# A change to a kernel

A Trainium2 kernel in Tile. Each change is traced through the code before it is run; then its result is given, and at the end why.

## The inputs

From the reference program:

~~~python
D_MODEL = 1024
BATCH = 1
SEQ = 1024
DEPTH = 1
GRID_W = 64
D_MIX = 2 * D_MODEL
SSM_HEADS = 16
SSM_HEAD_DIM = 64
D_SSM = SSM_HEADS * SSM_HEAD_DIM
SSM_GROUPS = 2
HEADS_PER_GROUP = SSM_HEADS // SSM_GROUPS
D_STATE = 128
D_CONV = 5
CHUNK = 128
CONV_DIM = D_SSM + 2 * SSM_GROUPS * D_STATE
NA_HEADS = 16
NA_HEAD_DIM = 64
D_NA = NA_HEADS * NA_HEAD_DIM
NA_MAX_ROWS = 8
NA_COLS = 16
D_FF = 4 * D_MODEL
PROJ_DIM = D_SSM + CONV_DIM + 2 * SSM_HEADS + 3 * D_NA
EPS = 1e-5
kernel_name = "hymba_ssd_natten_sqrelu_block"
_drawn_inputs = setup_inputs
def setup_inputs(seed: int = 0) -> dict:
    key = jax.random.key(seed)
    ks = jax.random.split(key, 20)
    f32 = jnp.float32
    L = DEPTH
    nrm = lambda k, shape, s: jax.random.normal(k, shape, f32) * s
    dt0 = jnp.exp(jax.random.uniform(ks[4], (L, 2, SSM_HEADS), f32, np.log(1e-3), np.log(1e-1)))
    dt_bias = dt0 + jnp.log(-jnp.expm1(-dt0))
    a_log = jnp.log(jax.random.uniform(ks[5], (L, 2, SSM_HEADS), f32, 1.0, 16.0))
    return {
        "x": jax.random.normal(ks[0], (BATCH, SEQ, D_MODEL), f32),
        "norm_mix_w": 1.0 + nrm(ks[1], (L, D_MODEL), 0.02),
        "w_in": nrm(ks[2], (L, D_MODEL, PROJ_DIM), D_MODEL ** -0.5),
        "conv_w": nrm(ks[3], (L, D_CONV, CONV_DIM), D_CONV ** -0.5),
        "conv_b": nrm(ks[6], (L, CONV_DIM), 0.02),
        "dt_bias_fwd": dt_bias[:, 0],
        "dt_bias_bwd": dt_bias[:, 1],
        "a_log_fwd": a_log[:, 0],
        "a_log_bwd": a_log[:, 1],
        "d_skip": 1.0 + nrm(ks[7], (L, SSM_HEADS), 0.02),
        "ssm_norm_w": 1.0 + nrm(ks[8], (L, D_SSM), 0.02),
        "q_norm_w": 1.0 + nrm(ks[9], (L, NA_HEAD_DIM), 0.02),
        "k_norm_w": 1.0 + nrm(ks[10], (L, NA_HEAD_DIM), 0.02),
        "rel_pos_bias": nrm(ks[11], (L, NA_HEADS, 2 * NA_MAX_ROWS - 1, 2 * NA_COLS - 1), 0.1),
        "w_out": nrm(ks[12], (L, D_MIX, D_MODEL), D_MIX ** -0.5),
        "norm_mlp_w": 1.0 + nrm(ks[13], (L, D_MODEL), 0.02),
        "w_mlp_in": nrm(ks[14], (L, D_MODEL, D_FF), D_MODEL ** -0.5),
        "w_mlp_out": nrm(ks[15], (L, D_FF, D_MODEL), D_FF ** -0.5),
    }
def setup_inputs(seed=0):
    import zlib
    import numpy as np
    out = dict(_drawn_inputs(seed))
    spreads = {}
    factors = {'norm_mix_w': 2.885,
     'conv_b': 2.881,
     'd_skip': 8.0,
     'ssm_norm_w': 5.012,
     'q_norm_w': 8.0,
     'k_norm_w': 8.0,
     'rel_pos_bias': 6.867,
     'norm_mlp_w': 3.349}
    for name, (base, spread) in spreads.items():
        noise = np.random.default_rng([zlib.crc32(name.encode()), seed]).standard_normal(out[name].shape)
        drawn = base * np.exp(spread * noise) if base else spread * noise
        out[name] = __import__('jax').numpy.asarray(drawn.astype(out[name].dtype))
    for name, factor in factors.items():
        out[name] = (out[name] * factor).astype(out[name].dtype)
    return out
~~~

## The kernel

This version passes the check below. Parts that the changes do not touch are left out, as marked.

~~~python
from contextlib import ExitStack
import numpy as np
import concourse.bass as bass
import concourse.tile as tile
from concourse import mybir
from concourse._compat import with_exitstack
F32 = mybir.dt.float32
F32R = mybir.dt.float32r
BF16 = mybir.dt.bfloat16
I32 = mybir.dt.int32
AF = mybir.ActivationFunctionType
ALU = mybir.AluOpType
PSUM = bass.MemoryType.PSUM
DRAM = bass.MemoryType.DRAM
P = 128
T = 1024
D = 1024
NT = T // P
KD = D // P
PROJ = 5664
OFF_Z, OFF_X, OFF_DT, OFF_Q, OFF_K, OFF_V = 0, 1024, 2560, 2592, 3616, 4640
DFF = 4096
EPS = 1e-5
NEG = -1.0e30
HD = 64
def shape_constants():
    i = np.arange(P)
    ident = np.eye(P, dtype=np.float32)
    tri_f = (i[:, None] <= i[None, :]).astype(np.float32)
    tri_b = (i[:, None] >= i[None, :]).astype(np.float32)
    ones = np.ones((P, P), np.float32)
    cst = np.concatenate([ident, tri_f, tri_b, ones], axis=1)
    lmask = (i[None, :] < i[:, None]).astype(np.int32)
    qi, qj = i // 8, i % 8
    r0 = np.clip(qi - 4, 0, 8)
    r = np.arange(16)
    rowok = (r[None, :] >= r0[:, None]) & (r[None, :] < r0[:, None] + 8)
    parts = []
    for blk, deltas in ((3, (-1, 0, 1)), (0, (0, 1)), (7, (-1, 0))):
        c0 = np.clip(8 * blk + qj - 8, 0, 48)
        for dl in deltas:
            c = 8 * (blk + dl) + np.arange(8)
            colok = (c[None, :] >= c0[:, None]) & (c[None, :] < c0[:, None] + 16)
            ok = rowok[:, :, None] & colok[:, None, :]
            parts.append(np.where(ok, 0.0, NEG).astype(np.float32).reshape(P, P))
    return cst, lmask, np.concatenate(parts, axis=1)
@with_exitstack
def hymba_block(
# ... lines 49 to 72 left out
):
    nc = tc.nc
    mul, add, sub = ALU.mult, ALU.add, ALU.subtract
    cp = ctx.enter_context(tc.tile_pool(name="cp", bufs=1))
    wp = ctx.enter_context(tc.tile_pool(name="wp", bufs=1))
    ps = ctx.enter_context(tc.tile_pool(name="ps", bufs=1, space=PSUM))
    dr = ctx.enter_context(tc.tile_pool(name="dr", bufs=1, space=DRAM))
    phase = {}
    def enter_phase(ph, i, mm, extra):
        phase["ps"] = ph.enter_context(
            tc.tile_pool(name=f"ps{i}", bufs=1, space=PSUM, reuse_waits="tile")
# ... lines 84 to 89 left out
        if extra:
            wx = ph.enter_context(tc.tile_pool(name=f"wx{i}", bufs=1, reuse_waits="tile"))
            phase["w"] += [wx] * extra
            phase["r"] += [wx]
    def ps_mm(name="mm"):
        return phase["ps"].tile([P, 512], F32, tag="mm", name=name, bufs=phase["mm"])
    def ps_tp(name="tp"):
        return ps.tile([P, 512], F32, tag="tp", name=name, bufs=2)
    def ps_s(name="s"):
        return ps.tile([P, 512], F32, tag="s", name=name, bufs=2)
    def ps_v(name="v"):
        return phase["ps"].tile([P, 512], F32, tag="v", name=name, bufs=phase["v"])
    q_dr = dr.tile([8, 4, HD, T], F32, name="q_dr")
    k_dr = dr.tile([2, 2, 4, P, T], F32, name="k_dr")
    v_dr = dr.tile([NT, P, 16, 2, HD], F32, name="v_dr")
    sz_dr = dr.tile([NT, P, D], F32, name="sz_dr")
    xs_dr = dr.tile([NT, P, D], F32, name="xs_dr")
    y1_dr = dr.tile([NT, P, D], F32, name="y1_dr")
    y_dr = dr.tile([NT, P, D], F32, name="y_dr")
    na_dr = dr.tile([NT, P, D], F32, name="na_dr")
    cum_dr = dr.tile([2, P, P], F32, name="cum_dr")
    t2_dr = dr.tile([16, 16, 8, 384], F32, name="t2_dr")
    t1_dr = dr.tile([16, 8, 31, 24], F32, name="t1_dr")
    ident = cp.tile([P, P], F32, name="ident")
    half = cp.tile([P, 8], F32, name="half")
    nc.gpsimd.memset(half, -0.5)
    def load_w(view, lo_eng, n=1024):
# ... lines 117 to 120 left out
        raw = rpool.tile(
            [P, 1024], F32, tag="wraw", name="wraw", bufs=phase["r"].count(rpool)
        )
        hi = pool.tile([P, 1024], F32R, tag="wh", name="wh", bufs=nb)
        lo = pool.tile([P, 1024], F32R, tag="wl", name="wl", bufs=nb)
# ... lines 126 to 128 left out
        nc.sync.dma_start(dst, view)
        nc.scalar.activation(hi[:, 0:n], raw[:, 0:n], AF.Copy)
        lo_eng.tensor_tensor(
            lo[:, 0:n], raw[:, 0:n], hi[:, 0:n].bitcast(F32), op=sub
        )
        return hi, lo
    def load_w_nat(src, r0, nk, c0, lo_eng):
        tiles = []
        for k2 in range(nk // 2):
            v = src[r0 + 256 * k2 : r0 + 256 * (k2 + 1), c0 : c0 + 512]
            tiles.append(load_w(v.rearrange("(a p) f -> p a f", p=P), lo_eng))
        def get(k):
            hi, lo = tiles[k // 2]
            s = slice((k % 2) * 512, (k % 2) * 512 + 512)
            return hi[:, s], lo[:, s]
        return get
    def load_w_col(src, c0, n, lo_eng):
        v = src[:, c0 : c0 + n]
        hi, lo = load_w(v.rearrange("(k p) f -> p k f", p=P), lo_eng, KD * n)
        def get(k):
            s = slice(k * n, (k + 1) * n)
            return hi[:, s], lo[:, s]
        return get
    def mm3(pt, ah, al, bh, bl, first, last):
        nc.tensor.matmul(pt, lhsT=ah, rhs=bh, start=first, stop=False)
        nc.tensor.matmul(pt, lhsT=ah, rhs=bl, start=False, stop=False)
        return nc.tensor.matmul(pt, lhsT=al, rhs=bh, start=False, stop=last)
    def split_from_psum(hi, lo, src, scalar=None):
        if scalar is None:
            nc.scalar.activation(hi, src, AF.Copy)
            nc.vector.tensor_tensor(lo, src, hi.bitcast(F32), op=sub)
        else:
            nc.scalar.activation(hi, src, AF.Copy, scale=scalar)
            nc.vector.scalar_tensor_tensor(
                lo, src, scalar, hi.bitcast(F32), op0=mul, op1=sub
            )
    def to_grid(dst, h):
        v = dst.rearrange("p (i b j) -> p b i j", b=8, j=8)
        return v[:, 4 * h : 4 * h + 4]
    def from_blocks(src):
        return src.rearrange("p (b i j) -> p b i j", b=4, j=8)
    def inv_rms(pool, ss, n, width, tag):
        r = pool.tile([P, width], F32, tag=tag, name=tag, bufs=2)
        nc.gpsimd.tensor_scalar(r, ss, 1.0 / n, EPS, op0=mul, op1=add)
        nc.gpsimd.tensor_tensor(r, r, half[:, 0:width], op=ALU.pow)
        return r
    def transpose_split(th, tl, t, hn):
        for g in range(2):
            pt = (ps_tp if g else ps_s)("ptn")
            for j in range(4):
                k = 4 * g + j
                nc.tensor.transpose(
                    pt[:, j * P : (j + 1) * P], hn[:, k * P : (k + 1) * P], ident
                )
            dst = (slice(None), slice(4 * g, 4 * g + 4), slice(t * P, (t + 1) * P))
            split_from_psum(th[dst], tl[dst], pt.rearrange("p (j t) -> p j t", j=4))
    with ExitStack() as ph:
        enter_phase(ph, 1, 3, 1)
        hp = ph.enter_context(tc.tile_pool(name="hp", bufs=1))
        hTh = hp.tile([P, KD, T], F32R, name="hTh")
        hTl = hp.tile([P, KD, T], F32R, name="hTl")
        sp = ph.enter_context(tc.tile_pool(name="sp", bufs=1, side="right"))
        bT = sp.tile([P, 2, T], F32, name="bT")
        cT = sp.tile([P, 2, T], F32, name="cT")
        bNh = sp.tile([P, NT, 2, P], F32R, name="bNh")
        bNl = sp.tile([P, NT, 2, P], F32R, name="bNl")
        acum = sp.tile([P, 2, NT, 16], F32, name="acum")
        c1 = sp.tile([P, 2, NT, 16], F32, name="c1")
        e1 = sp.tile([P, 2, NT, 16], F32, name="e1")
        ed = sp.tile([P, 2, NT, 16], F32, name="ed")
        wd = sp.tile([P, 2, NT, 16], F32, name="wd")
        dt = sp.tile([P, 2, NT, 16], F32, name="dt")
        rcol = cp.tile([P, NT], F32, name="rcol")
        with ExitStack() as p0:
            xp = p0.enter_context(tc.tile_pool(name="xp", bufs=2, side="right", reuse_waits="tile"))
            wb = xp.tile([P, D], F32, name="wb", bufs=1)
            ssq = xp.tile([P, NT], F32, name="ssq", bufs=1)
# ... lines 206 to 208 left out
            def sumsq(t):
                nc.scalar.activation(
                    xts[t], xts[t], AF.Square, accum_out=ssq[:, t : t + 1]
                )
            for t in range(NT):
                xt = xp.tile([P, D], F32, tag="xt", name="xt", bufs=6)
                xts.append(xt)
                hn = xp.tile([P, D], F32, tag="hn", name="hn", bufs=2)
# ... lines 217 to 242 left out
        prow = sp.tile([82, P], F32, name="prow", bufs=1)
# ... lines 244 to 251 left out
        pcol = cp.tile([P, 82], F32, name="pcol")
# ... lines 253 to 256 left out
        cst = sp.tile([P, 3, P], F32, name="cst")
        nc.sync.dma_start(cst, cst_d[:, P:].rearrange("p (a f) -> p a f", a=3))
        tri_f, tri_b, ones = (cst[:, i] for i in range(3))
        lmask = sp.tile([P, P], I32, name="lmask")
        nc.sync.dma_start(lmask, lmask_d)
        dsk = sp.tile([P, 16], F32, name="dsk")
        nc.sync.dma_start(dsk, d_skip.partition_broadcast(P)[:, 0, :])
        def proj_col(get, m, h, pt):
            for k in range(KD):
                wh, wl = get(k)
                s = (slice(None), k, slice(h * 512, (h + 1) * 512))
                mm3(pt[0:m, :], wh, wl, hTh[s], hTl[s], k == 0, k == KD - 1)
        with ExitStack() as p1:
            qp = p1.enter_context(tc.tile_pool(name="qp", bufs=2, side="right", reuse_waits="tile"))
            rrow = qp.tile([P, T], F32, name="rrow", bufs=1)
            for h in range(2):
                dg = qp.tile([P, 4, P], F32, tag="dg", name="dg", bufs=1)
# ... lines 274 to 282 left out
            def decays():
                wraw = qp.tile([P, KD, 32], F32, tag="smxr", name="wraw", bufs=1)
# ... lines 285 to 287 left out
                wdt = qp.tile([P, KD, 2, 32], F32R, tag="xn", name="wdt")
# ... lines 289 to 292 left out
                dtT = qp.tile([P, T], F32, tag="acc", name="dtT")
# ... lines 294 to 316 left out
                bias = qp.tile([P, 2, 16], F32, name="bias", bufs=1)
                nega = qp.tile([P, 2, 16], F32, name="nega", bufs=1)
# ... lines 319 to 323 left out
                def tmp(name):
                    return qp.tile(sm, F32, tag="sm" + name, name=name, bufs=1)
                def bc(a):
                    return a.unsqueeze(2).broadcast_to(sm)
# ... lines 328 to 372 left out
                cum = qp.tile([P, 256], F32, name="cum", bufs=1)
# ... lines 374 to 376 left out
            def xbc(fts):
                todo = []
                for ft in fts:
                    eng = nc.gpsimd if ft > 7 else nc.vector
                    get = early.get(ft) or load_w_col(w_in[0], OFF_X + ft * P, P, eng)
                    ub = qp.tile([P, T + 4], F32, tag="ub", name="ub")
# ... lines 383 to 397 left out
            def conv(ft, ub):
                def tap(k):
                    return pcol[:, k * 12 + ft : k * 12 + ft + 1]
                acc = qp.tile([P, T], F32, tag="acc", name="acc")
# ... lines 402 to 416 left out
                xn = qp.tile([P, NT, P], F32, tag="xn", name="xn") if ft < 8 else None
# ... lines 418 to 445 left out
            for g in range(2):
                get = load_w_nat(w_in[0], 0, KD, OFF_Z + 512 * g, nc.vector)
                for t in range(NT):
# ... lines 449 to 452 left out
                    zs = qp.tile([P, 512], F32, tag="zs", name="zs")
                    nc.scalar.activation(zs, pt, AF.Silu, scale=rcol[:, t : t + 1])
                    nc.scalar.dma_start(szb[:, t, :, g * 512 : (g + 1) * 512], zs)
        def hb(v):
            return v.unsqueeze(2).broadcast_to([P, 8, HD])
        def h8(v):
            return v.rearrange("p (e d) -> p e d", d=HD)
        with ExitStack() as p2:
            qp = p2.enter_context(tc.tile_pool(name="qs", bufs=2, side="right", reuse_waits="tile"))
            zt = qp.tile([P, 192], F32, tag="y1", name="zt")
# ... lines 463 to 475 left out
            def decay_state(d, c, g, xw):
                prev = st[d][g]
                pS = ps_s("pS")
                xh = qp.tile([P, 512], F32R, tag="xh", name="xh", bufs=1)
                xl = qp.tile([P, 512], F32R, tag="xl", name="xl", bufs=1)
# ... lines 481 to 484 left out
                if prev is None:
                    new = qp.tile([P, 512], F32, tag=f"st{d}{g}", name="st", bufs=1)
# ... lines 487 to 491 left out
                sh = qp.tile([P, 512], F32R, tag=f"sh{g}", name="sh", bufs=1)
                sl = qp.tile([P, 512], F32R, tag=f"sl{g}", name="sl", bufs=1)
# ... lines 494 to 496 left out
            def carried(d, c, g):
                py = ps_s("py")
                ct = cT[:, g, c * P : (c + 1) * P]
                ch = qp.tile([P, P], F32R, tag="ch", name="ch", bufs=2)
                cl = qp.tile([P, P], F32R, tag="cl", name="cl", bufs=2)
                nc.scalar.activation(ch, ct, AF.Copy)
                nc.vector.tensor_tensor(cl, ct, ch.bitcast(F32), op=sub)
                mm3(py, ch, cl, *st[d][g][1:], True, True)
                yo = qp.tile([P, 512], F32, tag="yo", name="yo", bufs=1)
                e = e1[:, d, c, 8 * g : 8 * g + 8]
                nc.vector.tensor_tensor(h8(yo), h8(py), hb(e), op=mul)
                return yo
            def gated(y1, c, g):
                gs = slice(g * 512, (g + 1) * 512)
                sz = qp.tile([P, 512], F32, tag="sz", name="sz")
                nc.sync.dma_start(sz, sz_dr[c, :, gs])
                nc.vector.tensor_tensor(y1, y1, sz, op=mul)
                ss = qp.tile([P, 1], F32, tag="ss", name="ss")
                nc.scalar.activation(sz, y1, AF.Square, accum_out=ss)
                r = inv_rms(qp, ss, 512, 1, "ry")
                nc.scalar.activation(y1, y1, AF.Copy, scale=r)
                nc.scalar.dma_start(y_dr[c, :, gs], y1)
            def backward(c, g):
                hs = slice(8 * g, 8 * g + 8)
                cs = slice(c * P, (c + 1) * P)
                xs = qp.tile([P, 512], F32, tag="xs", name="xs")
# ... lines 523 to 529 left out
                cd = qp.tile([P, 1], F32, tag="cd", name="cd")
# ... lines 531 to 533 left out
                cf = qp.tile([P, 8], F32, tag="cf", name="cf")
# ... lines 535 to 538 left out
                for q in range(2):
                    h0 = 8 * g + 4 * q
                    rb = qp.tile([P, 2, 4, P], F32, tag="rb", name="rb", bufs=2)
# ... lines 542 to 574 left out
                y1 = qp.tile([P, 512], F32, tag="y1", name="y1")
# ... lines 576 to 582 left out
                else:
                    if c > 0:
                        yf = qp.tile([P, 512], F32, tag="yo", name="yf", bufs=1)
# ... lines 586 to 588 left out
                if c > 0:
                    xw = qp.tile([P, 512], F32, tag="xw", name="xw", bufs=1)
                    nc.gpsimd.tensor_tensor(h8(xw), h8(xs), hb(wd[:, 1, c, hs]), op=mul)
                    decay_state(1, c, g, xw)
            def forward(c, g):
# ... lines 594 to 599 left out
                if c >= NT // 2:
                    y1 = qp.tile([P, 512], F32, tag="y1", name="y1")
# ... lines 602 to 604 left out
                if c < NT - 1:
                    xs = qp.tile([P, 512], F32, tag="xs", name="xs")
                    nc.sync.dma_start(xs, xs_dr[c, :, gs])
                    xw = qp.tile([P, 512], F32, tag="xw", name="xw", bufs=1)
# ... lines 609 to 614 left out
            def qkv_proj(off, g):
                get = load_w_nat(w_in[0], 0, KD, off + 512 * g, nc.vector)
                for b in range(NT):
                    pt = ps_mm("pq")
                    for k in range(KD):
                        s = (slice(None), k, slice(b * P, (b + 1) * P))
                        mm3(pt, hTh[s], hTl[s], *get(k), k == 0, k == KD - 1)
                    yield b, pt, rcol[:, b : b + 1]
            def normed_split(pt, rt, w):
                qn = hp.tile([P, 512], F32, tag="qn", name="qn", bufs=2)
                nc.scalar.activation(qn, pt, AF.Square, scale=rt)
                ss = hp.tile([P, 8], F32, tag="sq", name="sq", bufs=2)
# ... lines 627 to 635 left out
                hl = hp.tile([P, 2, 512], F32R, tag="hl", name="hl", bufs=2)
                split_from_psum(hl[:, 0], hl[:, 1], tp, w)
                return hl.bitcast(F32).rearrange("f a (p t) -> f a p t", p=4)
            for g in range(2):
                ps4 = slice(4 * g, 4 * g + 4)
                for b, pt, rt in qkv_proj(OFF_Q, g):
                    hl = normed_split(pt, rt, pcol[:, 80:81])
                    s = slice(b * P, (b + 1) * P)
                    for j in range(2):
                        for a in range(2):
                            nc.scalar.dma_start(
                                q_dr[ps4, 2 * j + (a ^ j), :, s].rearrange("p d t -> d p t"),
                                hl[j * HD : (j + 1) * HD, a],
                            )
                for b, pt, rt in qkv_proj(OFF_K, g):
# ... lines 651 to 657 left out
                for b, pt, rt in qkv_proj(OFF_V, g):
                    hl = hp.tile([P, 8, 2, HD], F32R, tag="hl", name="hl", bufs=2)
                    split_from_psum(hl[:, :, 0], hl[:, :, 1], h8(pt), rt)
                    nc.scalar.dma_start(v_dr[b, :, 8 * g : 8 * g + 8], hl.bitcast(F32))
    ORD = (1, 2, 6, 5, 7, 3, 4)
    def chain(pt, ah, al, bh, bl, first, last):
        for a, b, f, l in ((ah, bh, first, False), (ah, bl, False, False), (al, bh, False, last)):
            nc.tensor.matmul(pt, lhsT=a, rhs=b, start=f, stop=l, skip_group_check=True)
    ring = {"raw": 0, "hl": 0}
    def ring_tile(key, pools, tags, dts):
        n = ring[key]
        ring[key] += 1
        pool = pools[n % len(pools)]
        return [
            pool.tile([P, 1024], d, tag=t, name=t, bufs=pools.count(pool))
            for t, d in zip(tags, dts)
        ]
    def split_to(hl, src, eng):
        nc.scalar.activation(hl[0], src, AF.Copy)
        eng.tensor_tensor(hl[1], src, hl[0].bitcast(F32), op=sub)
    x2_dr = dr.tile([NT, P, D], F32, name="x2_dr")
    act_dr = [dr.tile([7, P, 4, 512], F32, name=f"act_dr{i}") for i in range(4)]
    x2s = ExitStack()
    x2p = x2s.enter_context(tc.tile_pool(name="x2p", bufs=1, reuse_waits="tile"))
    x2 = x2p.tile([P, NT, D], F32, name="x2")
    b0s = ExitStack()
    with ExitStack() as ph:
        enter_phase(ph, 2, 2, 0)
        b0 = b0s.enter_context(
            tc.tile_pool(name="b0", bufs=2, side="right", reuse_waits="tile")
        )
        pa = ExitStack()
        yp, cb, yt, b1, ap = (
            pa.enter_context(
                tc.tile_pool(name=n, bufs=2, side="right", reuse_waits="tile")
            )
            for n in ("yp", "cb", "yt", "b1", "ap")
        )
        nam = cb.tile([P, 7 * P], F32, name="nam", bufs=1)
        nc.sync.dma_start(nam, namask_d)
        def split_na(yh, yl, y, eng):
            nc.scalar.activation(yh, y, AF.Copy)
            eng.tensor_tensor(yl, y, yh.bitcast(F32), op=sub)
        def w_out_part(part, yt):
            for f in range(4 * part + len(yt), 4 * part + 4):
                yl = yp.tile([P, T], F32R, tag="yl", name="yl", bufs=4)
                yh = yp.tile([P, T], F32R, tag="yh", name="yh", bufs=4)
                yf = yl.bitcast(F32)
                if f < 8:
                    nc.sync.dma_start(
                        yf.rearrange("p (c f) -> p c f", c=NT),
                        y_dr[:, :, f * P : (f + 1) * P].rearrange("c p f -> p c f"),
                    )
                    pts = []
                    for h in range(2):
                        pt = ps_tp("pty")
                        for j in range(4):
                            c = 4 * h + j
                            nc.tensor.transpose(
                                pt[:, j * P : (j + 1) * P], yf[:, c * P : (c + 1) * P], ident
                            )
                        pts.append(pt)
                    for h in range(2):
                        s = slice(h * 512, (h + 1) * 512)
                        split_from_psum(
                            yh[:, s], yl[:, s], pts[h], pcol[:, 72 + f : 73 + f]
                        )
                else:
                    nc.sync.dma_start(yf, na_dr[f - 8])
                    split_na(yh, yl, yf, nc.gpsimd)
                yt.append((yh, yl))
            for h, t in ((h, t) for h in range(2) for t in range(NT)):
                if t == 0:
                    get = load_w_nat(w_out[0], 512 * part, 4, 512 * h, nc.gpsimd)
                pt = ps_mm("po")
                s = slice(t * P, (t + 1) * P)
                for k in range(4):
                    yh, yl = yt[k]
                    mm3(pt, yh[:, s], yl[:, s], *get(k), k == 0, k == 3)
                d = x2[:, t, h * 512 : (h + 1) * 512]
                if part == 0:
                    nc.sync.dma_start(
                        d, x[0, t * P : (t + 1) * P, h * 512 : (h + 1) * 512]
                    )
                nc.vector.tensor_tensor(d, d, pt, op=add)
                yield
        filler = []
        done = [0]
        def fill(n=1):
            while filler and n:
                try:
                    next(filler[0])
                    n -= 1
                except StopIteration:
                    filler.pop(0)
        kls = {}
        def load_qkv(p):
            bp = (b0, b1)[p % 2]
            q = bp.tile([P, 2, T], F32R, tag="q", name="q", bufs=1)
            nc.sync.dma_start(q.bitcast(F32), q_dr[p].rearrange("(h a) d t -> (a d) h t", h=2))
            k = bp.tile([P, 2, T], F32R, tag="k", name="k", bufs=1)
            for j in range(2):
                nc.sync.dma_start(
                    k[j * HD : (j + 1) * HD].bitcast(F32), k_dr[p // 4, 0, p % 4].rearrange("(h d) t -> d h t", h=2)
                )
            if p < 2:
                kls[p] = bp.tile([P, 2, T], F32R, tag="kl", name="kl", bufs=1)
                for j in range(2):
                    nc.gpsimd.memset(kls[p][HD * (1 - j) : HD * (2 - j), j].bitcast(F32), 0.0)
            kl = kls[p % 2]
            for j in range(2):
                hp = slice(HD * j, HD * j + HD)
                nc.sync.dma_start(kl[hp, j].bitcast(F32), k_dr[p // 4, 1, p % 4, hp])
            v = bp.tile([P, NT, 2, P], F32R, tag="v", name="v", bufs=1)
            nc.sync.dma_start(
                v.bitcast(F32).rearrange("t b h e -> t b (h e)"),
                v_dr[:, :, 2 * p : 2 * p + 2].rearrange("b t h a d -> t b (h a d)"),
            )
            return q, k, kl, v
        def bias_for(h):
            raw = cb.tile([P, 384], F32, tag="braw", name="braw", bufs=1)
            nc.sync.dma_start(raw, t2_dr[h].rearrange("i j k -> (i j) k"))
            mb = cb.tile([P, 7 * P], F32, tag="mb", name="mb")
            v = raw.rearrange("p (r s c) -> p s r c", s=3, c=8)
            for o, a, b in ((0, 0, 3), (3, 1, 3), (5, 0, 2)):
                s = slice(o * P, (o + b - a) * P)
                nc.gpsimd.tensor_tensor(
                    mb[:, s].rearrange("p (s r c) -> p s r c", r=16, c=8),
                    v[:, a:b],
                    nam[:, s].rearrange("p (s r c) -> p s r c", r=16, c=8),
                    op=add,
                )
            return mb
        pth = ap.tile([P, NT, 3, P], F32R, name="pth", bufs=1)
        ptl = ap.tile([P, NT, 3, P], F32R, name="ptl", bufs=1)
        def attend(hh, mb, q, k, kl, v, yT):
            hp = slice(HD * hh, HD * hh + HD)
            nmx = ap.tile([P, 8], F32, tag="nmx", name="nmx")
            den = ap.tile([P, 8], F32, tag="den", name="den")
            pv = [ps_v("pv0"), None]
            def weigh(g):
                b0, b1 = max(g - 1, 0), min(g + 2, NT)
                for i in range(2):
                    c0, c1 = max(b0, 4 * i), min(b1, 4 * i + 4)
                    if c0 >= c1:
                        continue
                    first, last = g == 3 * i, g == 4 + 3 * i
                    if first and i:
                        pv[1] = ps_v("pv1")
                    for pt in (pth, ptl):
                        pvm = nc.tensor.matmul(
                            pv[i][:, (c0 - 4 * i) * P : (c1 - 4 * i) * P],
                            lhsT=v[:, g, hh],
                            rhs=pt[:, g, c0 - g + 1 : c1 - g + 1, :],
                            start=first and pt is pth,
                            stop=last and pt is ptl,
                            skip_group_check=True,
                        )
                    if last:
                        yo = to_grid(yT[hp], i)
                        nc.scalar.copy(yo, from_blocks(pv[i][0:HD]))
                        nc.vector.tensor_tensor(
                            yo, yo, from_blocks(pv[i][HD:P]), op=add
                        )
                return pvm
            for b in range(NT):
                g0, g1 = max(b - 1, 0), min(b + 2, NT)
                m = g1 - g0
                n = m * P
                o = (3 if b == 0 else 5 if b == NT - 1 else 0) * P
                qs, ks = slice(b * P, (b + 1) * P), slice(g0 * P, g1 * P)
                pt = ps_s("psc")
                nc.tensor.matmul(
                    pt[:, 0:n], lhsT=q[:, hh, qs], rhs=k[:, hh, ks], start=True, stop=False
                )
                mark = nc.tensor.matmul(
                    pt[:, 0:n], lhsT=q[:, hh, qs], rhs=kl[:, hh, ks], start=False, stop=True
                )
                pr = ap.tile([P, 384], F32, tag="pr", name="pr", bufs=4)
                db = den[:, b : b + 1]
                nc.vector.tensor_tensor_reduce(
                    pr[:, 0:n],
                    pt[:, 0:n],
                    mb[:, o : o + n],
                    scale=-1.0,
                    scalar=3.0e38,
                    op0=add,
                    op1=ALU.min,
                    accum_out=nmx[:, b : b + 1],
                )
                nc.scalar.activation(
                    pr[:, 0:n],
                    pr[:, 0:n],
                    AF.Exp,
                    bias=nmx[:, b : b + 1],
                    scale=-1.0,
                    accum_out=db,
                )
                nc.vector.reciprocal(db, db)
                nc.vector.tensor_scalar(pr[:, 0:n], pr[:, 0:n], db, None, op0=mul)
                pp = ps_tp("ptp")
                for j in range(m):
                    s = slice(j * P, (j + 1) * P)
                    nc.tensor.transpose(pp[:, s], pr[:, s], ident)
                s0 = 2 * g0 + b + 1
                hi, lo = (
                    t.rearrange("p g s q -> p (g s) q")[:, s0 : s0 + 2 * m - 1 : 2, :]
                    for t in (pth, ptl)
                )
                pv3 = pp[:, 0:n].rearrange("p (j q) -> p j q", q=P)
                split_from_psum(hi, lo, pv3)
                if b > 2:
                    weigh(b - 3)
                done[0] += 1
                if done[0] * 44 // 128 > (done[0] - 1) * 44 // 128:
                    with tc.issue_after(mark.ins):
                        fill()
            weigh(NT - 3)
            weigh(NT - 2)
            return mark, weigh(NT - 1)
        filler += [w_out_part(0, []), w_out_part(1, []), w_out_part(2, [])]
        last = []
        fill(2)
        for p in range(8):
            q, k, kl, v = load_qkv(p)
            if p == 7:
                for j, tag in enumerate(("q", "k", "v")):
                    hl = b0.tile([P, 2, T], F32R, tag=tag, name="hl", bufs=1)
                    yf = hl[:, 1].bitcast(F32)
                    nc.sync.dma_start(yf, na_dr[4 + j])
                    split_na(hl[:, 0], hl[:, 1], yf, nc.gpsimd)
                    last.append((hl[:, 0], hl[:, 1]))
            yT = yt.tile([P, T], F32, tag="yT", name="yT", bufs=1)
            for hh in range(2):
                marks = attend(hh, bias_for(2 * p + hh), q, k, kl, v, yT)
            if p < 7:
                nc.sync.dma_start(na_dr[p], yT)
            else:
                hl = b0.tile([P, 2, T], F32R, tag="kl", name="hl", bufs=1)
                split_na(hl[:, 0], hl[:, 1], yT, nc.vector)
                last.append((hl[:, 0], hl[:, 1]))
        for i in (0, 1):
            with tc.issue_after(marks[i].ins):
                fill()
        fill(-1)
        get0 = load_w_nat(w_out[0], 1536, 4, 0, nc.gpsimd)
        pa.close()
        wq, hA = (
            b0s.enter_context(tc.tile_pool(name=n, bufs=1, side="right", reuse_waits="tile"))
            for n in ("wq", "hA")
        )
        hc = {}
        def hc_tile(i, n):
            if i in (5, 6):
                tag = {(6, 0): "q", (6, 1): "k", (5, 0): "v", (5, 1): "kl"}[i, n]
                return b0.tile([P, 4, 512], F32R, tag=tag, name=f"h{i}", bufs=1)
            return hA.tile([P, 4, 512], F32R, tag=f"h{i}{n}", name=f"h{i}")
        def side_pair(i, n):
            t = hA.tile([P, 2, 1024], F32R, tag=f"h{i}{n}", name="wside")
            return t[:, 0], t[:, 1]
        for i in (1, 2, 3):
            hc[i] = [hc_tile(i, n) for n in range(2)]
        np_ = ph.enter_context(tc.tile_pool(name="np", bufs=2, reuse_waits="tile"))
        wb = np_.tile([P, D], F32, name="wb2", bufs=1)
        nc.sync.dma_start(wb, norm_mlp_w.partition_broadcast(P)[:, 0, :])
        h1 = []
        for k2 in range(2):
            raw = wp.tile([P, 1024], F32, tag="wraw", name="wraw", bufs=2)
# ... lines 926 to 929 left out
            )
            h1.append(side_pair(7, k2))
            split_to(h1[k2], raw, (nc.gpsimd, nc.vector)[k2])
        def get1(k):
            s = slice((k % 2) * 512, (k % 2) * 512 + 512)
            return h1[k // 2][0][:, s], h1[k // 2][1][:, s]
        def turned(src, i, t, tag):
            pt = tag("ptn")
            for j in range(4):
                nc.tensor.transpose(pt[:, j * P : (j + 1) * P], src[:, j * P : (j + 1) * P], ident)
            s = (slice(None), slice(None), slice(t * P, t * P + P))
            split_from_psum(hc[i][0][s], hc[i][1][s], pt.rearrange("p (j t) -> p j t", j=4))
        def factors(t):
            if t < 4:
                turned(x2[:, t, 0:512], 1, t, ps_tp)
                turned(x2[:, t, 512:1024], 2, t, ps_s)
                return
            u, v = x2[:, t - 4, :], x2[:, t, :]
            turned(v[:, 512:1024], 3, t - 4, ps_tp)
            for o, p, q in (
                (u[:, 0:512], v[:, 0:512], u[:, 0:512]),
# ... lines 951 to 955 left out
        before = None
        for t in range(NT):
            xt = x2[:, t, :]
            for h, get in enumerate((get0, get1)):
                pt = ps_mm("po")
                s = slice(t * P, (t + 1) * P)
                for k in range(4):
                    yh, yl = last[k]
                    mm3(pt, yh[:, s], yl[:, s], *get(k), k == 0, k == 3)
                d = xt[:, h * 512 : (h + 1) * 512]
                nc.vector.tensor_tensor(d, d, pt, op=add)
            nc.sync.dma_start(x2_dr[t], xt)
            jk = np_.tile([P, D], BF16, tag="jk", name="jk", bufs=1)
            ss = np_.tile([P, 1], F32, tag="ss", name="ss")
            nc.scalar.activation(jk, xt, AF.Square, accum_out=ss)
            r = inv_rms(np_, ss, D, 1, "r0")
            nc.vector.scalar_tensor_tensor(xt, xt, r, wb, op0=mul, op1=mul)
            if before is not None:
                factors(before)
            before = t
    raws, hls = [wp] * 2 + [wq] * 6, [wp] * 3
    def raw_tile():
        return ring_tile("raw", raws, ("wraw",), (F32,))[0]
    def w_split(src, eng):
        hl = ring_tile("hl", hls, ("wh", "wl"), (F32R, F32R))
        split_to(hl, src, eng)
        return hl
    with ExitStack() as ph:
        phase["ps"] = ph.enter_context(
            tc.tile_pool(name="ps3", bufs=1, space=PSUM, reuse_waits="tile")
# ... lines 986 to 988 left out
        def t_factor(i):
            hc[i] = [hc_tile(i, n) for n in range(2)]
            for t in range(4):
                u, v = x2[:, t, :], x2[:, t + 4, :]
                src = {6: v[:, 512:1024], 5: u[:, 0:512], 7: v[:, 0:512], 4: u[:, 512:1024]}[i]
                turned(src, i, t, ps_s)
        class Block:
            def __init__(self, fb):
                self.fb = fb
                self.a = {}
                self.load("11")
                self.X = [ps_mm("px1") for _ in range(2)]
                self.w = {}
            def load(self, *names):
                for n in names:
                    if n in self.a:
                        continue
                    kh, fh = int(n[1]) - 1, int(n[0]) - 1
                    self.a[n] = raw_tile()
                    c0 = self.fb * 512 + fh * 256
                    nc.sync.dma_start(
                        self.a[n].rearrange("p (k f) -> p k f", k=4),
                        w_mlp_in[0][kh * 512 : (kh + 1) * 512, c0 : c0 + 256].rearrange(
                            "(k p) f -> p k f", p=P
                        ),
                    )
            def split(self, i, hl=None):
# ... lines 1016 to 1018 left out
                if i == 6:
                    a["s1"], a["s2"] = raw_tile(), raw_tile()
                    nc.vector.tensor_tensor(a["s1"], a["21"], a["22"], op=add)
                    nc.vector.tensor_tensor(a["s2"], a["s1"], a["11"], op=sub)
                    nc.vector.tensor_tensor(a["21"], a["11"], a["21"], op=sub)
                elif i == 3:
                    nc.vector.tensor_tensor(a["12"], a["12"], a["s2"], op=sub)
                src = a[{1: "11", 2: "12", 3: "12", 4: "22", 5: "s1", 6: "s2", 7: "21"}[i]]
                if hl is None:
                    self.w[i] = w_split(src, nc.gpsimd)
                else:
                    split_to(hl, src, nc.gpsimd)
                    self.w[i] = hl
            def product(self, i):
                if i == 2:
                    self.Y = [ps_tp("py1") for _ in range(2)]
                elif i == 5:
                    self.Y = [ps_s("pz1") for _ in range(2)]
                self.to = self.X if i in (1, 6, 7, 4) else self.Y
                wh, wl = self.w[i]
                hh, hl = hc[i]
                for j in range(2):
                    for k in range(4):
                        s = slice(k * 256 + j * P, k * 256 + j * P + P)
                        chain(
                            self.to[j], wh[:, s], wl[:, s], hh[:, k], hl[:, k],
                            i in (1, 2, 5) and k == 0, k == 3,
                        )
            def tiles(self):
                cA, cB, sA, sB = (
                    hq.tile([P, 2, 2, 512], F32, tag="q", name="cq", bufs=4) for _ in range(4)
                )
                self.c = {1: cA[:, 0], 2: cA[:, 1], 3: cB[:, 0], 4: cB[:, 1]}
                self.s = sA[:, 0], sA[:, 1], sB[:, 0]
            def store(self, i, src):
                (nc.gpsimd if self.fb == 7 else nc.sync).dma_start(
                    act_dr[self.fb // 2][i - 1, :, 2 * (self.fb % 2) : 2 * (self.fb % 2) + 2, :],
                    src,
                )
# ... lines 1058 to 1104 left out
        hq = ph.enter_context(tc.tile_pool(name="hq", bufs=1, reuse_waits="tile"))
        for fb in range(8):
            kb = (k0, k1)[fb] if fb < 2 else Block(fb)
            kb.load("12", "21", "22")
            kb.tiles()
            for i in ORD:
                if i not in kb.w:
                    kb.split(i)
                if not (i == 1 and fb < 2 or i == 2 and fb == 0):
                    kb.product(i)
                elif i == 1:
                    kb.to = kb.X
                else:
                    kb.to = kb.Y
                kb.sums(i)
    b0s.close()
    with ExitStack() as ph:
        phase["ps"] = ph.enter_context(
            tc.tile_pool(name="ps4", bufs=1, space=PSUM, reuse_waits="tile")
        )
        rb, wy, x0, ra, a2, a1, ar_ = (
            ph.enter_context(tc.tile_pool(name=n, bufs=1, side="right", reuse_waits="tile"))
            for n in ("rb", "wy", "x0", "ra", "a2", "a1", "ar")
        )
        x1, a3 = (
            ph.enter_context(tc.tile_pool(name=n, bufs=1, reuse_waits="tile")) for n in ("x1", "a3")
        )
        acc = [p.tile([P, NT // 2, D], F32, name="acc") for p in (x0, x1)]
# ... lines 1133 to 1138 left out
        def raw_of(n):
            if n in ("11", "21"):
                return ring_tile("raw", raw_a, ("wraw",), (F32,))[0]
            return ring_tile("rb", raw_b, ("wraw",), (F32,))[0]
        def a_load(fb, i, u):
            ar = ar_.tile([P, 1024], F32, tag="ar", name="ar", bufs=4)
            nc.sync.dma_start(
                ar.rearrange("p (a t) -> p a t", a=2), act_dr[fb][i - 1, :, 2 * u : 2 * u + 2, :]
            )
            return ar
        def a_split(ar):
            pool = ahl[ring["ahl"] % 6]
            ring["ahl"] += 1
            t = pool.tile([P, 2, 1024], F32R, tag="ahl", name="ahl", bufs=2)
            split_to((t[:, 0], t[:, 1]), ar, nc.vector)
            return t[:, 0], t[:, 1]
        for fb in range(4):
            bq = [{}, {}]
            for n in ("11", "21", "12", "22"):
                for q in bq:
                    q[n] = raw_of(n)
            first = {}
            with ExitStack() as order:
                if fb == 1:
                    order.enter_context(tc.issue_after(begun.ins))
                for n in ("11", "21", "12", "22"):
# ... lines 1165 to 1173 left out
                    if n in ("11", "21"):
                        i = 1 if n == "11" else 2
                        first[i] = [a_load(fb, i, u) for u in range(2)]
            X = [ps_mm("px2") for _ in range(4)]
            Y = [ps_tp("py2"), ps_tp("py2"), ps_s("py2"), ps_s("py2")]
            for i in ORD:
                wa = []
                for u in range(2):
# ... lines 1182 to 1190 left out
                    src = q[{1: "11", 2: "21", 3: "22", 4: "21", 5: "t1", 6: "t2", 7: "12"}[i]]
                    ar = first[i][u] if i in first else a_load(fb, i, u)
                    wa.append((a_split(ar), w_split(src, nc.gpsimd)))
                if fb == 0 and i in (1, 6):
                    h = i == 6
                    for t in range(4):
                        begun = nc.sync.dma_start(acc[h][:, t, :], x2_dr[4 * h + t])
                if i == 5:
                    Y = [ps_tp("pz2"), ps_tp("pz2"), ps_s("pz2"), ps_s("pz2")]
                for t in range(4):
                    pt = (X if i in (1, 6, 7, 4) else Y)[t]
                    ts = slice(t * P, t * P + P)
                    for u in range(2):
                        (ah, al), (wh, wl) = wa[u]
                        for a in range(2):
                            s = slice(a * 512 + t * P, a * 512 + t * P + P)
                            d = slice(a * 512, a * 512 + 512)
                            chain(
                                pt, ah[:, s], al[:, s], wh[:, d], wl[:, d],
                                i in (1, 2, 5) and u + a == 0, u + a == 2,
                            )
                    th, dh = {1: (0, 0), 2: (0, 0), 6: (0, 1), 3: (0, 1), 5: (1, 1), 7: (1, 1), 4: (1, 0)}[i]
                    tt = 4 * th + t
                    d = acc[th][:, t, dh * 512 : (dh + 1) * 512]
                    nc.vector.tensor_tensor(d, d, pt, op=add)
                    if fb == 3 and i in (2, 7, 3, 4):
                        nc.sync.dma_start(
                            out[0, tt * P : (tt + 1) * P, dh * 512 : (dh + 1) * 512], d
                        )
_INS = [
# ... lines 1221 to 1233 left out
    "rel_pos_bias",
    "w_out",
    "norm_mlp_w",
    "w_mlp_in",
    "w_mlp_out",
]
def kernel(**inputs):
    import concourse.bacc as bacc
    from concourse.bass_utils import run_bass_kernel_spmd
    nc = bacc.Bacc("TRN2", target_bir_lowering=False, num_devices=1)
    arrays, args = {}, []
    given = [(f"in_{n}_dram", np.ascontiguousarray(inputs[n])) for n in _INS]
    shaped = zip(("cst_dram", "lmask_dram", "namask_dram"), shape_constants())
    for name, a in given + list(shaped):
        arrays[name] = a
        args.append(
            nc.dram_tensor(name, a.shape, mybir.dt.from_np(a.dtype), kind="ExternalInput").ap()
        )
    args.append(nc.dram_tensor("out_0_dram", (1, T, D), F32, kind="ExternalOutput").ap())
    with tile.TileContext(nc, schedule_with_timeline_sim=True) as tc:
        hymba_block(tc, *args)
    r = run_bass_kernel_spmd(nc, [arrays], core_ids=[0])
    return r.results[0]["out_0_dram"]
~~~

## The check

Each version is built for the chip and then run in the instruction-level simulator with its race detector on. The run must end, and the outputs must be finite and agree with the reference within bounds. A version can fail by a data race, a semaphore race, a deadlock, NaN or inf, wrong values, a read of memory that it has not written, or a refusal by the build. The simulator fills memory that was never written with NaN and refuses most reads of bytes that still belong to an earlier tile. Tile gives a tile its slot at its first write; tiles of one tag take their slots in the order in which the code first writes them, while other ready work may be reordered; a deadlock over slots is found when the kernel is built.

## Change 1, to the kernel above

~~~diff
--- before.py
+++ after.py
@@ -1,4 +1,5 @@
 from contextlib import ExitStack
+from functools import partial
 import numpy as np
 import concourse.bass as bass
 import concourse.tile as tile
@@ -790,34 +791,47 @@
             return mb
         pth = ap.tile([P, NT, 3, P], F32R, name="pth", bufs=1)
         ptl = ap.tile([P, NT, 3, P], F32R, name="ptl", bufs=1)
-        def attend(hh, mb, q, k, kl, v, yT):
-            hp = slice(HD * hh, HD * hh + HD)
+        def attend(hh, mb, q, k, kl, v, yn, late):
             nmx = ap.tile([P, 8], F32, tag="nmx", name="nmx")
             den = ap.tile([P, 8], F32, tag="den", name="den")
             pv = [ps_v("pv0"), None]
             def weigh(g):
                 b0, b1 = max(g - 1, 0), min(g + 2, NT)
-                for i in range(2):
-                    c0, c1 = max(b0, 4 * i), min(b1, 4 * i + 4)
-                    if c0 >= c1:
-                        continue
-                    first, last = g == 3 * i, g == 4 + 3 * i
+                for c in range(b0, b1):
+                    i = c // 4
+                    first = g == 3 * i and c == max(b0, 4 * i)
                     if first and i:
                         pv[1] = ps_v("pv1")
-                    for pt in (pth, ptl):
-                        pvm = nc.tensor.matmul(
-                            pv[i][:, (c0 - 4 * i) * P : (c1 - 4 * i) * P],
-                            lhsT=v[:, g, hh],
-                            rhs=pt[:, g, c0 - g + 1 : c1 - g + 1, :],
-                            start=first and pt is pth,
-                            stop=last and pt is ptl,
-                            skip_group_check=True,
-                        )
+                    c0 = (c - 4 * i) * P
+                    last = g == 4 + 3 * i and c == min(b1, 4 * i + 4) - 1
+                    nc.tensor.matmul(
+                        pv[i][:, c0 : c0 + P],
+                        lhsT=pth[:, g, c - g + 1, :],
+                        rhs=v[:, g, hh],
+                        start=first,
+                        stop=False,
+                        skip_group_check=True,
+                    )
+                    pvm = nc.tensor.matmul(
+                        pv[i][:, c0 : c0 + HD],
+                        lhsT=ptl[:, g, c - g + 1, :],
+                        rhs=v[:, g, hh, 0:HD],
+                        start=False,
+                        stop=last,
+                        skip_group_check=True,
+                    )
                     if last:
-                        yo = to_grid(yT[hp], i)
-                        nc.scalar.copy(yo, from_blocks(pv[i][0:HD]))
-                        nc.vector.tensor_tensor(
-                            yo, yo, from_blocks(pv[i][HD:P]), op=add
+                        parts = pv[i].rearrange("p (b a d) -> p b a d", a=2, d=HD)
+                        bs = slice(4 * i, 4 * i + 4)
+                        nc.vector.reciprocal(den[:, bs], den[:, bs])
+                        yo = ap.tile([P, 4, HD], F32, tag="yo", name="yo")
+                        nc.scalar.copy(yo, parts[:, :, 1])
+                        nc.vector.tensor_tensor(yo, yo, parts[:, :, 0], op=add)
+                        nc.gpsimd.tensor_tensor(
+                            yn[:, bs, hh],
+                            yo,
+                            den[:, bs].unsqueeze(2).broadcast_to([P, 4, HD]),
+                            op=mul,
                         )
                 return pvm
             for b in range(NT):
@@ -853,8 +867,6 @@
                     scale=-1.0,
                     accum_out=db,
                 )
-                nc.vector.reciprocal(db, db)
-                nc.vector.tensor_scalar(pr[:, 0:n], pr[:, 0:n], db, None, op0=mul)
                 pp = ps_tp("ptp")
                 for j in range(m):
                     s = slice(j * P, (j + 1) * P)
@@ -868,6 +880,8 @@
                 split_from_psum(hi, lo, pv3)
                 if b > 2:
                     weigh(b - 3)
+                if b == 3 and late:
+                    late.pop()()
                 done[0] += 1
                 if done[0] * 44 // 128 > (done[0] - 1) * 44 // 128:
                     with tc.issue_after(mark.ins):
@@ -875,27 +889,47 @@
             weigh(NT - 3)
             weigh(NT - 2)
             return mark, weigh(NT - 1)
-        filler += [w_out_part(0, []), w_out_part(1, []), w_out_part(2, [])]
-        last = []
-        fill(2)
-        for p in range(8):
-            q, k, kl, v = load_qkv(p)
-            if p == 7:
+        def turn_out(p, yn):
+            yf = hl = None
+            if p < 7:
+                yf = yt.tile([P, T], F32, tag="yT", name="yT", bufs=1)
+            else:
+                hl = b0.tile([P, 2, T], F32R, tag="kl", name="hl", bufs=1)
+            for h in range(2):
+                pt = ps_tp("pty")
+                for j in range(4):
+                    nc.tensor.transpose(
+                        pt[:, j * P : (j + 1) * P],
+                        yn[:, 4 * h + j].rearrange("p a d -> p (a d)"),
+                        ident,
+                    )
+                if p < 7:
+                    nc.scalar.copy(to_grid(yf, h), from_blocks(pt))
+                else:
+                    hi, lo = to_grid(hl[:, 0], h), to_grid(hl[:, 1], h)
+                    split_from_psum(hi, lo, from_blocks(pt))
+            if p < 7:
+                nc.sync.dma_start(na_dr[p], yf)
+            else:
+                last.append((hl[:, 0], hl[:, 1]))
+            if p == 6:
                 for j, tag in enumerate(("q", "k", "v")):
                     hl = b0.tile([P, 2, T], F32R, tag=tag, name="hl", bufs=1)
                     yf = hl[:, 1].bitcast(F32)
                     nc.sync.dma_start(yf, na_dr[4 + j])
                     split_na(hl[:, 0], hl[:, 1], yf, nc.gpsimd)
                     last.append((hl[:, 0], hl[:, 1]))
-            yT = yt.tile([P, T], F32, tag="yT", name="yT", bufs=1)
+        filler += [w_out_part(0, []), w_out_part(1, []), w_out_part(2, [])]
+        last = []
+        late = []
+        fill(2)
+        for p in range(8):
+            q, k, kl, v = load_qkv(p)
+            yn = yt.tile([P, NT, 2, HD], F32, tag="yn", name="yn", bufs=1)
             for hh in range(2):
-                marks = attend(hh, bias_for(2 * p + hh), q, k, kl, v, yT)
-            if p < 7:
-                nc.sync.dma_start(na_dr[p], yT)
-            else:
-                hl = b0.tile([P, 2, T], F32R, tag="kl", name="hl", bufs=1)
-                split_na(hl[:, 0], hl[:, 1], yT, nc.vector)
-                last.append((hl[:, 0], hl[:, 1]))
+                marks = attend(hh, bias_for(2 * p + hh), q, k, kl, v, yn, late)
+            late.append(partial(turn_out, p, yn))
+        late.pop()()
         for i in (0, 1):
             with tc.issue_after(marks[i].ins):
                 fill()
@@ -1240,7 +1274,9 @@
 def kernel(**inputs):
     import concourse.bacc as bacc
     from concourse.bass_utils import run_bass_kernel_spmd
-    nc = bacc.Bacc("TRN2", target_bir_lowering=False, num_devices=1)
+    nc = bacc.Bacc(
+        "TRN2", target_bir_lowering=False, num_devices=1, dynamic_dma_scratch_size=4096
+    )
     arrays, args = {}, []
     given = [(f"in_{n}_dram", np.ascontiguousarray(inputs[n])) for n in _INS]
     shaped = zip(("cst_dram", "lmask_dram", "namask_dram"), shape_constants())
~~~

### Trace

Step 1. The diff, hunk by hunk.
- Import of `partial`.
- `attend` takes `yn, late` in place of `yT`.
- `weigh` runs per query block `c`, with `pth`/`ptl` as stationary operand and `v` as moving operand. It touches `pv[0]`, `pv[1]`, `den`, a new `ap` tag `yo` ([P,4,64], 2 buffers) and `yn`.
- The per-block reciprocal and scaling of `pr` are removed.
- A deferred `late.pop()()` runs at `b == 3`.
- `turn_out` is new: `ps_tp` tiles, `yT`, b0 tags `q`, `k`, `v`, `kl`, and `na_dr`.
- The main loop gets `yn` (`yt`, 1 buffer, [P,8,2,64]).
- `dynamic_dma_scratch_size=4096` is passed.

Step 2. Orientation. `pth` is written at index 2*g0+b+1+2j of the joined (g s) axis. With g = g0+j that is 3g + (b-g+1), and the partitions are keys. So `lhsT=pth[:, g, c - g + 1, :]` is [keys, queries of c] and `rhs=v[:, g, hh]` is [keys, 128], which gives [queries, (a d)]. Columns 0:64 of each block collect ph·vh, and 64:128 collect ph·vl. The second matmul adds pl·vh to 0:64. Only pl·vl is dropped, a product of two residues that is negligible. Both operands are F32R in SBUF, K=128, M=128, N=128 or 64, and the output is fp32 within one bank. The values are right.

Step 3. Are the start flags right? g=0: c=0 has `first` true (0 == max(0,0)) and starts; c=1 has it false. The Trainium skill's PSUM page says that a first matmul clears the bits of the whole bank and that a later one without the flag overwrites where the bit is clear. So columns 128:256 are overwritten by the first 128-wide matmul, and `ptl` then adds. g=3: blocks 2, 3, 4; for c=4, i=1, `first` is 3==3 and 4==max(2,4), so `pv[1]` is created and started. Block 5 first appears at g=4, block 7 at g=6, all 128 wide and without start. No second start falls in either bank. In every block the full-width `pth` write comes before the 64-wide one.

Step 4. When is `last` met? i=0: g=4, c=3 equals min(6,4)-1. Block 3 is touched by g=2,3,4, so it is complete. c=4 and 5 then go to `pv[1]`, and g=5 starts at c=4, so nothing writes `pv[0]` after it is read. i=1: g=7, c=7 equals min(8,8)-1. Each fires once.

Step 5. Do the slots of `pth` exist when read? `weigh(b-3)` reads query blocks up to b-1. The tail calls g=5,6,7 follow b=7. All were written by `split_from_psum` in the same `attend`. For g=0 slot 0 is never read, because c starts at 0, giving slot 1; for g=7 slots 0 and 1 are read. The unwritten edge slots stay unread.

Step 6. Evacuation. `pv[i].rearrange("p (b a d) -> p b a d", a=2, d=HD)` gives 4x2x64 = 512. The ScalarE copy takes the low part; the VectorE add takes `yo` in SBUF and one PSUM input, within the rule of one PSUM input. The GpSimd multiply takes `yo`, `den` and `yn`, all in SBUF, so the ban on GpSimd in PSUM is not touched. The shapes are [P,4,64] on all three.

Step 7. Is `den` complete and inverted once? i=0 runs in `weigh(4)`, called at b=7, so columns 0..3 are written by the Exp's `accum_out`. i=1 runs in `weigh(7)`, with columns 4..7 done. The slices are disjoint, so each column is inverted once. `den` holds a sum that includes exp(0)=1, so no division by zero occurs. Unnormalised `pr` lies in (0,1], and dividing after the sum is the same result. The removed vector operations carried the wait from `pr` to the transpose; now the transpose reads `pr` straight after the Exp, and Tile draws that dependency from the access.

Step 8. `yn` with one buffer. The `yn` of p+1 is named before `turn_out(p)` reads the old one. Its first write is in `weigh(4)`, at b=7 of hh=0, while `turn_out(p)` is traced at b=3 of that same `attend`. The slot is given at the first write, so the old readers precede it and no cycle arises. Both hh halves are written before the transposes: hh=0 and hh=1 fill `yn[:, bs, hh]` for bs 0..3 and 4..7. `late` is empty at p=0 and, after the pop, at hh=1. At p=7 it pops `turn_out(6)`; the call after the loop pops `turn_out(7)`.

Step 9. `turn_out` layout. `yn[:, 4h+j]` as (a d) is [128 queries, 128]; transposed, its rows are hh*64+d, which is what the old `yT[hp]` held. `from_blocks(pt)` is [P,4,16,8] and matches `to_grid(yf, h)`. h=0,1 cover all eight blocks. The p=7 branch writes hi and lo with the same three free dims that the removed add used; the VectorE operation has one PSUM input.

Step 10. b0 tags. At p=7 `load_qkv` uses b1. In `turn_out(6)` the tags `q`, `k`, `v` replace p=6's tiles, whose readers were all traced in the two p=6 calls. `kl` in b0 is `kls[0]`, last read at p=6 and replaced in `turn_out(7)`. `last` gets na 4, 5, 6 and then 7, the order that `w_out` rows 1536 onward need. `na_dr[6]` is stored just before those loads, and `na_dr[4]` and `[5]` earlier.

Step 11. Can the filler read `na_dr[0..3]` too early, now that the stores are later? Each part yields 16 times. Part 2 begins at the 33rd yield: 2 up front plus the 31st from blocks, at done=91 (91*44//128=31), inside p=5. `turn_out(3)` runs at p=4, b=3, about done=67. The stores come first by 23 blocks.

Step 12. `ps_tp`, 2 buffers. `turn_out` takes one, fills and evacuates it, then the next, after `pp` has been split and before the fill. The filler's pair is first written afterwards. The `issue_after(mark.ins)` edges bind only later instructions to an earlier matmul, and no `turn_out` instruction is inside that block. No circle forms.

Step 13. Space. Growth is `yn` 4096 B plus `yo` 2x1024 B = 6144 B. The scratch shrinks from the 16 KiB per partition that the skill's SBUF page gives to 4096 B, which frees 12288 B. The net is 6144 B more room in this phase, and all other phases gain 12288 B. Buffer counts in `load_w` are left out, so the total cannot be formed, but the balance favours fitting.

Step 14. Is the smaller scratch enough? The printed GpSimd DMA is `store` at fb == 7: 128 partitions, 4 KiB contiguous in DRAM per partition, a few descriptors of 16 B per partition. Nothing there nears the size of a ring in 4 KiB. The skill does not say how a ring is sized from this option, so this stays the weakest point.

Step 15. Pools. `pa.close()` follows `turn_out(7)` and `fill(-1)`, so `yt` and `ap` close after every use. `turn_out` sees the outer `b0` pool; the names `b0, b1` in `weigh` are local to it. `last` is bound before any call.

Step 16. Weighing. No certain fault was found. The riskiest new access is the bank shared by four accumulating blocks with one start, closed by `first = g == 3 * i and c == max(b0, 4 * i)` together with the full-width `pth` write before each `ptl` one. What remains is the reduced DMA scratch and the unseen builder checks. The forecast is that the version passes.

Verdict before the run: it passes the check (chance of passing: 85 in 100).

### Result

The version passed the check. It also gave the right result on a Trainium2 chip.

## Why change 1 passed

A near version produced NaN or inf:

~~~text
NonfiniteError: na_dr_73 has 131072 nan elements, 100%
~~~

From that version to this one:

~~~diff
--- before.py
+++ after.py
@@ -913,4 +913,11 @@
             else:
                 last.append((hl[:, 0], hl[:, 1]))
+            if p == 6:
+                for j, tag in enumerate(("q", "k", "v")):
+                    hl = b0.tile([P, 2, T], F32R, tag=tag, name="hl", bufs=1)
+                    yf = hl[:, 1].bitcast(F32)
+                    nc.sync.dma_start(yf, na_dr[4 + j])
+                    split_na(hl[:, 0], hl[:, 1], yf, nc.gpsimd)
+                    last.append((hl[:, 0], hl[:, 1]))
         filler += [w_out_part(0, []), w_out_part(1, []), w_out_part(2, [])]
         last = []
@@ -919,11 +926,4 @@
         for p in range(8):
             q, k, kl, v = load_qkv(p)
-            if p == 7:
-                for j, tag in enumerate(("q", "k", "v")):
-                    hl = b0.tile([P, 2, T], F32R, tag=tag, name="hl", bufs=1)
-                    yf = hl[:, 1].bitcast(F32)
-                    nc.sync.dma_start(yf, na_dr[4 + j])
-                    split_na(hl[:, 0], hl[:, 1], yf, nc.gpsimd)
-                    last.append((hl[:, 0], hl[:, 1]))
             yn = yt.tile([P, NT, 2, HD], F32, tag="yn", name="yn", bufs=1)
             for hh in range(2):
~~~

The place that could most easily break is the hand-over of head pair 6 through `na_dr`. The change delays the output of pairs 0 to 6: `late.append(partial(turn_out, p, yn))` queues it, and `if b == 3 and late:` inside the next pair's `attend` emits it. `na_dr[6]` is therefore written only partway through p = 7.

In the passing version the loads `nc.sync.dma_start(yf, na_dr[4 + j])` stand in `turn_out` under `if p == 6:`, after `nc.sync.dma_start(na_dr[p], yf)`. All of `na_dr[4]`, `[5]` and `[6]` are then stored earlier in program order, and Tile orders each load behind its store.

The near version kept the loads at the top of the p = 7 iteration, before any `attend` of that pair. There `na_dr[4]` and `na_dr[5]` had been stored, but `turn_out(6)` had not been emitted. The message reports 131072 NaN elements, 100%. That is 128 × 1024, exactly one `na_dr` slice, so the slice is very likely `na_dr[6]`; the message does not print the index. The kernel before the change could load at that point because it stored `na_dr[p]` at the end of each iteration.

The rule comes from the code and the check: a read of a DRAM slice, such as `na_dr[6]`, traced before the first write of that slice finds memory never written, which the simulator fills with NaN.

The trace in hindsight. Step 10 decided it: "`na_dr[6]` is stored just before those loads". Step 11 covers the other readers of `na_dr`, and its counts (done = 91 and 67) recount correctly.

Step 5 is false in "reads query blocks up to b-1": `weigh(b - 3)` has g = b-3 and reads c up to g+1 = b-2. Its conclusion that every block is written first still holds. Step 7 is false in "Unnormalised `pr` lies in (0,1]": masked entries carry the bias of -1.0e30 and their Exp is 0, so the range is [0,1]. Dividing after the sum is unaffected.

Steps 13 and 14 rested on left-out buffer counts and on unseen ring sizing. The pass, and the right result on the chip, settle that the space and the 4096-byte scratch suffice for this kernel.

To carry over. When a change defers a store to a later point of the loop, list every load of that DRAM tensor and check that each is still traced after the store of its own index, the last index above all.
